# A change to a kernel

A Trainium2 kernel in raw Bass. Each change is traced through the code before it is run; then its result is given, and at the end why.

## The inputs

From the reference program:

~~~python
D_MODEL = 1024
BATCH = 1
SEQ = 256
DEPTH = 1
HEAD_DIM = 64
A_GROUPS = 4
A_WIDTH = A_GROUPS * HEAD_DIM
CHUNK = 128
B_HEADS = 6
B_WIDTH = B_HEADS * HEAD_DIM
DIL_PAIRS = ((128, 1), (512, 4), (2048, 16))
C_HEADS_PER_GROUP = 2
C_GROUPS = len(DIL_PAIRS)
C_HEADS = C_GROUPS * C_HEADS_PER_GROUP
C_WIDTH = C_HEADS * HEAD_DIM
C_DILATIONS = tuple(d for (w, d) in DIL_PAIRS for _ in range(C_HEADS_PER_GROUP))
N_OFFSETS = DIL_PAIRS[0][0] // DIL_PAIRS[0][1] + 1
MIX_WIDTH = A_WIDTH + B_WIDTH + C_WIDTH
IN_WIDTH = 2 * A_WIDTH + 3 * B_WIDTH + 3 * C_WIDTH
Q_BLOCK = 128
D_FF = 2816
CONV_WIDTH = 3
ROPE_THETA = 10000.0
EPS = 1e-6
N_MOD = 6
DEPTH_2 = 2
GRID_W = 64
N_HEADS = 16
N_KV_HEADS = 4
HEAD_DIM_2 = D_MODEL // N_HEADS
GROUP = N_HEADS // N_KV_HEADS
ATTN_QKV = N_HEADS * HEAD_DIM_2 + 2 * N_KV_HEADS * HEAD_DIM_2
GLA_HEADS = 4
GLA_DK = D_MODEL // 2 // GLA_HEADS
GLA_DV = D_MODEL // GLA_HEADS
GLA_QK = GLA_HEADS * GLA_DK
GLA_V = GLA_HEADS * GLA_DV
def setup_inputs(seed=0):
    out = dict(first_inputs(seed))
    for name, value in second_inputs(seed + 1).items():
        if name != "x":
            out[name + "_2"] = value
    return out
def setup_inputs(seed=0):
    import zlib
    import numpy as np
    out = dict(_drawn_inputs(seed))
    spreads = {}
    factors = {'g_sgu': 3.627,
     'conv_b': 2.971,
     'attn_q_norm_2': 8.0,
     'attn_k_norm_2': 6.744,
     'gla_b_gate_2': 3.091,
     'gla_out_norm_2': 3.114}
    for name, (base, spread) in spreads.items():
        noise = np.random.default_rng([zlib.crc32(name.encode()), seed]).standard_normal(out[name].shape)
        drawn = base * np.exp(spread * noise) if base else spread * noise
        out[name] = __import__('jax').numpy.asarray(drawn.astype(out[name].dtype))
    for name, factor in factors.items():
        out[name] = (out[name] * factor).astype(out[name].dtype)
    return out
~~~

## The kernel

This version passes the check below. Parts that the changes do not touch are left out, as marked.

~~~python
from contextlib import ExitStack
import numpy as np
import concourse.bass as bass
from concourse import mybir
ALU = mybir.AluOpType
ACT = mybir.ActivationFunctionType
AX = mybir.AxisListType
F32 = mybir.dt.float32
F32R = mybir.dt.float32r
P = 128
D = 1024
S = 256
KT = D // P
# ... lines 14 to 20 left out
CHUNK = KT * S
RAW_SLOTS = 4
SPLIT_SLOTS = 3
SP3 = 3 * P
ADA_BANK = 7
IN_BANKS = range(3)
MAGIC = 12582912.0
TWO_PI = (6.28125, 0.0019350051879882812, 3.0199159819e-07)
PI_BELOW = 3.1415925
# ... lines 30 to 35 stand in the diff
GLA = [12, 0, 1, 2, 3, 4, 5, 6, 7, 8, 9, 10, 11]
CONST_W = {
    "ident": P, "ones": P, "inv_freq": 1, "eps": 1, "one": 1, "ada_pick": 2, "ada_all": 1, "rope_swap": P, "tail": P, "tail_all": P, "before": P, "window": 3 * SP3, "upto": P,
    "axial_cos": S, "axial_sin": S, "head_mean": P,
    "head_pick": 2, "after": S, "twice": S, "scan_fwd": S, "scan_bwd": S,
# ... lines 41 to 48 left out
ROWS = [
    {"c": 8},
    {"b_ada": 48, "g_mix": 8, "g_ffn": 8, "g_final": 8, "g_sgu": 2},
# ... lines 52 to 87 left out
    out["after"], out["twice"] = np.tile(k > q, (1, TT)), np.tile(1.0 + (k == q), (1, TT))
# ... lines 89 to 97 left out
def weight_stream():
    ada = [("ada", p, q) for p in range(2, 6) for q in range(4)]
# ... lines 100 to 118 left out
STREAM = weight_stream()
LOAD_OF = {key: n for n, key in enumerate(STREAM)}
SPLITS = [key for key in STREAM if key[0] != "ada"]
SPLIT_OF = {key: n for n, key in enumerate(SPLITS)}
def schedule():
    ada = [("ada", p, q) for p in range(2, 6) for q in range(4)]
    s = [("setup",), ("ada", 1, 0), ("ada", 1, 1), ("turn_x",), ("rows", 1), ("ada", 1, 2), ("root", 0), ("ada", 1, 3),
         ("quarters", 0), ("mod", 1), ("gains", 0), ("total", 0), ("shift", 0), ("normed", 0), ("round", 0),
         ("shift", 1), ("round_low", 0), ("mod", 0, 0), ("first", 0), ("shift", 2), ("in_part", 0), ("shift", 3), ("in_part", 1),
         ("mod", 0, 1), ("first", 1), ("in_part", 2), ("in_part", 3)]
    extra = {0: [("angles",)], 1: [("rope", 0), ("rope", 1)], 2: [("rope", 2), ("rope", 3)], 3: [("rope", 4), ("rope", 5), ("w_sp",)],
# ... lines 130 to 135 left out
             10: [("stick_b", 4), ("stick_b", 5), ("win_c", 0), ("win_c", 1), ("split", 1, 0), ("split", 1, 1),
                  ("stick_c", 0), ("win_c", 2), ("win_c", 3), ("win_d", 0), ("stick_c", 1), ("split", 1, 2),
                  ("win_c", 4), ("win_c", 5), ("win_d", 1), ("split", 1, 3), ("stick_c", 2), ("mod", 3),
                  ("win_d", 2), ("split", 1, 4), ("split", 1, 5), ("split", 1, 6), ("split", 1, 7)]}
    extra[5].append(("mod", 2))
    for n in range(11):
# ... lines 142 to 148 stand in the diff
        s += [("ff_up", i)] if i < FF_STEPS else []
        s += [("mod", 5), ("gains", 3)] if i == 1 else []
        s += [("down", "down", i - 1)] if i > 0 else []
    s += [("add_down", "down"), ("unscaled", 3)] + [("squares", 2, n) for n in range(4)]
# ... lines 153 to 202 left out
def build(nc, a, out, known):
    marks, banks, counts, sems = {}, {}, {}, {}
    ctx = ExitStack()
    with ctx:
# ... lines 207 to 212 left out
        def mark(name, *event, by=1):
            counts[name] = counts.get(name, 0) + by
            assert (name, *event) not in marks, (name, event)
            marks[(name, *event)] = (name, counts[name])
            return sem(name), by
# ... lines 218 to 220 left out
        def at(*event):
            name, value = (event[0], 1) if known is None else known[0][event]
            return sem(name), value
        raw = sb("raw", [P, RAW_SLOTS, CHUNK])
# ... lines 225 to 229 left out
        mod = sb("mod", [P, 48])
        gain = sb("gain", [P, 4, KT])
        c_rep = sb("c_rep", [P, KT, 32])
        ada = sb("ada", [P, 2, D])
# ... lines 234 to 253 left out
        def cst(name):
            o, w = CONST_AT[name]
            return const[:, o:o + w]
        def col(name, i=0, n=1):
            return cols[:, COL_AT[name] + i:COL_AT[name] + i + n]
# ... lines 259 to 266 left out
        def take(pe, *job):
            if job[0] == "in":
                b = IN_BANKS[ring["chunks"] % len(IN_BANKS)]
                ring["chunks"] += 1
            else:
                b = ring["set"][ring["n"] % len(ring["set"])]
                ring["n"] += 1
            if b in ring["last"]:
                pe.wait_ge(*evacuated(*ring["last"][b]))
            ring["last"][b] = job
            banks[job] = b
            return psum[b]
        def bank(*job):
            return psum[0 if known is None else known[1][job]]
# ... lines 281 to 321 left out
        def wview(buf, slot, kt):
            return buf[:, slot, :].rearrange("p (k c) -> p k c", k=kt)
# ... lines 324 to 331 left out
        def landed(n):
            return at(f"raw_landed{n % RAW_SLOTS}", n)
        block = ctx.enter_context(nc.Block())
        @block.sync
        def _(sp):
# ... lines 337 to 394 left out
            def load_const(part):
                o, n = CONST_PARTS[part]
                sp.dma_start(const[:, o:o + n], a["const"][:, o:o + n]).then_inc(*mark(f"{part}_landed", 0, by=16))
            def load_rest():
                sp.dma_start(pos_i[:, :], a["positions"].broadcast_to([P, S])).then_inc(*mark("pos_landed", 0, by=16))
                load_const("rope_const")
            def load_mixers():
                load_const("more_const")
                sp.dma_start(w_sp_r, a["w_sp"][0].rearrange("g t s -> t g s")).then_inc(*mark("w_sp_landed", 0, by=16))
            def load_b_sp():
                for g in range(4):
                    sp.dma_start(b_sp_b[64 * (g % 2):64 * (g % 2) + 64, g // 2, :],
                                 a["b_sp"][0, g:g + 1, :].broadcast_to([64, P])).then_inc(*mark("b_sp_landed", g, by=16))
            between = {LOAD_OF[("ada", 1, 3)]: lambda: load_rows(1), LOAD_OF[("in", 1)] + 1: load_rest, LOAD_OF[("in", 2)] + 1: load_mixers,
                       LOAD_OF[("in", 3)]: lambda: load_rows(2), LOAD_OF[("in", 3)] + 1: lambda: load_rows(3),
                       LOAD_OF[("in", 4)]: lambda: load_rows(4), LOAD_OF[("in", 5)]: load_b_sp,
                       LOAD_OF[("gate", 4)]: lambda: load_const("late_const")}
            load_rows(0)
            load_const("const")
            for n, key in enumerate(STREAM):
                if n in between:
                    between[n]()
                if n >= RAW_SLOTS:
                    old = STREAM[n - RAW_SLOTS]
                    if old[0] == "ada":
                        sp.wait_ge(*at("ada_added", *old[1:]))
                    else:
                        sp.wait_ge(*at("w_lo", SPLIT_OF[old]))
                slot = n % RAW_SLOTS
                if key[0] == "wo":
                    t, c0 = key[1] // 2, 512 * (key[1] % 2)
                    w = a["attn_w_o_2"][0][:, c0:c0 + 512].rearrange("(t e j p) c -> t e p j c", t=2, e=2, j=4)
                    for e in range(2):
                        event = (n,) if e else (n, "part", e)
                        sp.dma_start(wview(raw, slot, 4)[HD * e:HD * e + HD, :, :], w[t, e])\
# ... lines 430 to 432 left out
                for j, (c0, src) in enumerate(parts):
                    dst = wview(raw, slot, kt)[:, :, c0:c0 + src.shape[2]]
                    event = (n,) if j == len(parts) - 1 else (n, "part", j)
                    sp.dma_start(dst, src).then_inc(*mark(f"raw_landed{slot}", *event, by=16))
            for t in range(TT):
                sp.wait_ge(*at("y_right", t))
                sp.dma_start(out[0, t * P:(t + 1) * P, 512:D], y_rows[:, t, 512:D])\
                    .then_inc(*mark("out_landed", t, by=16))
            sp.wait_ge(*at("out_landed", TT - 1))
            sp.wait_ge(*at("out_left_landed", TT - 1))
        @block.scalar
        def _(act):
            done = {"hi": 0}
            def weights_upto(n):
                while done["hi"] <= min(n, len(SPLITS) - 1):
                    m = done["hi"]
                    r = LOAD_OF[SPLITS[m]]
                    act.wait_ge(*landed(r))
                    if m >= SPLIT_SLOTS:
                        act.wait_ge(*at("chunk_used", m - SPLIT_SLOTS))
                    act.activation(chunk(w_hi, m % SPLIT_SLOTS, SPLITS[m]), chunk_raw(r % RAW_SLOTS, SPLITS[m]),
                                   ACT.Copy).then_inc(*mark("w_hi", m))
# ... lines 455 to 457 left out
            def high(idx, k, src, func=ACT.Copy, **kw):
# ... lines 459 to 469 left out
                act.activation(tiles(idx, k)[0], src, func, **kw).then_inc(*mark("high", idx, k))
# ... lines 471 to 481 left out
            def quarters(i):
                act.wait_ge(*at("job", "quarter", i))
                n = 2 if i == 2 else 1
                act.activation(work[:, 0:n, :].rearrange("p n s -> p (n s)"), bank("quarter", i)[:, 0:n * S], ACT.Copy)\
                    .then_inc(*mark("act_read", "quarter", i))
# ... lines 487 to 498 left out
            def total(i):
                act.wait_ge(*at("job", "sum", i))
                act.activation(rstd[:, :], bank("sum", i)[:, 0:S], ACT.Ln, scale=1.0 / (32 * D), bias=cst("eps"))\
                    .then_inc(*mark("act_read", "sum", i))
                act.wait_ge(*at("act_read", "sum", i))
                act.activation(rstd[:, :], rstd[:, :], ACT.Exp, scale=-0.5).then_inc(*mark("rstd", i))
            def copy(job, dst, func=ACT.Copy, **kw):
                act.wait_ge(*at("job", *job))
                act.activation(dst, bank(*job)[:, 0:S], func, **kw).then_inc(*mark("act_read", *job))
            def setup():
                act.dma_start(x_rows, a["x"][0].rearrange("(t p) c -> p t c", p=P)).then_inc(*mark("x_landed", 0, by=16))
                act.wait_ge(*at("cols", 0))
                act.activation(c_rep[:, :, :], col("c", 0, KT).rearrange("p (k o) -> p k o", o=1).broadcast_to([P, KT, 32]),
# ... lines 512 to 518 stand in the diff
                    act.activation(ada[:, p % 2, 0:512], bank("ada", p)[:, :], ACT.Copy).then_inc(*mark("act_read", "ada", p))
            def shift(c):
                if c % 2 == 1:
                    act.wait_ge(*at("ada_added", 0, c))
# ... lines 523 to 528 stand in the diff
                    act.activation(x_t[:, 2 * j:2 * j + 2, :], bank("x", j)[:, :].rearrange("p (k s) -> p k s", k=2),
                                   ACT.Copy).then_inc(*mark("act_read", "x", j))
                    for k in (2 * j, 2 * j + 1):
                        same(("x_new", 0, k), ("act_read", "x", j))
            def angles():
# ... lines 534 to 536 left out
            def root(i):
# ... lines 538 to 542 left out
            def round_first(n):
                weights_upto(n)
            def first(c):
                act.wait_ge(*at("dve_read", "mod", 0, c))
                for k in range(4 * c, 4 * c + 4):
                    act.wait_ge(*at("normed", 0, k))
                    high(0, k, y_t[:, k, :], ACT.Identity, bias=mod[:, k:k + 1])
            def scaled(i):
                for k in range(KT):
                    act.wait_ge(*at("normed", i, k))
# ... lines 553 to 584 left out
            def stick_a(h):
# ... lines 586 to 590 left out
                act.activation(stick(h), stick(h), ACT.Ln, bias=cst("one")).then_inc(*mark("stick_act", h, 2))
            def stick_b(h):
                act.wait_ge(*at("stick_tail", h))
                act.activation(stick(h), bank("stick", h)[:, 0:SP3], ACT.Exp).then_inc(*mark("act_read", "stick", h))
# ... lines 595 to 605 left out
            def win_c(h):
                act.wait_ge(*at("job", "win_t", h))
                act.activation(win_pt(h), bank("win_t", h)[:, 0:SP3], ACT.Copy).then_inc(*mark("act_read", "win_t", h))
            def project(kind, n):
                ahead((kind, n))
            def ff_up(i):
                if i == 1:
                    act.wait_ge(*at("ada_added", 5, 3))
# ... lines 614 to 650 left out
            def q_a(t):
# ... lines 652 to 660 left out
                act.activation(q_sq[:, t % 2, :], bank(*job)[:, 0:S], ACT.Square).then_inc(*mark("act_read", *job))
# ... lines 662 to 664 left out
            def k_b(t):
                act.wait_ge(*at("job", "k_mean", t))
                act.activation(k_rms[:, t, :], bank("k_mean", t)[:, 0:S], ACT.Ln, bias=cst("eps"))\
                    .then_inc(*mark("act_read", "k_mean", t))
                act.wait_ge(*at("act_read", "k_mean", t))
# ... lines 670 to 680 left out
            def att_exps(t):
# ... lines 682 to 684 left out
                for n in range(2):
                    for q in range(TT):
                        j = TT * n + q
                        act.activation(att_p[:, 2 * (t % 2) + n, q, :], bank("att", t, n)[:, q * S:(q + 1) * S], ACT.Exp,
                                       scale=q_mean[:, q, 2 * t + n:2 * t + n + 1], bias=pair_small(t, 1)[:, j:j + 1],
                                       accum_out=pair_small(t, 2)[:, j:j + 1])\
                            .then_inc(*(mark("act_read", "att", t, n) if q else mark("att_exp", t, n)))
            def att_b(t):
                for n in range(2):
# ... lines 694 to 696 left out
                    act.activation(att_pt[:, 2 * (t % 2) + n, :, :],
                                   bank("att_t", t, n)[:, :].rearrange("p (k s) -> p k s", k=TT), ACT.Copy)\
                        .then_inc(*mark("act_read", "att_t", t, n))
# ... lines 700 to 703 left out
            def mlp_up(layer, i, m=0):
# ... lines 705 to 723 left out
            def gla(n, m=0):
# ... lines 725 to 731 left out
            def silu(j):
                act.wait_ge(*at("dve_read", "gla", 9 + j // 2, j % 2))
                act.activation(gr[:, j, :], gr[:, j, :], ACT.Silu).then_inc(*mark("gla_gate", j))
            def gate(h):
# ... lines 736 to 738 left out
                for n in range(2):
                    act.activation(work[:, n, :], bank("logit", h)[:, n * S:(n + 1) * S], ACT.Abs,
                                   bias=col("b_gate", 4 * n + h)).then_inc(*mark("gate_abs", h, n))
# ... lines 742 to 744 left out
                act.activation(work[:, 0:2, :], work[:, 0:2, :], ACT.Ln, bias=cst("one")).then_inc(*mark("gate_ln", h))
# ... lines 746 to 751 left out
            def mix(h):
# ... lines 753 to 755 left out
                act.activation(pair[:, h % 2, :, :], bank("pair_fwd", h)[:, :].rearrange("p (t s) -> p t s", t=TT),
                               ACT.Copy).then_inc(*mark("act_read", "pair_fwd", h))
# ... lines 758 to 764 left out
            def head_root(h):
# ... lines 766 to 768 left out
                act.activation(work[:, h, :], bank("gla_sum", h)[:, 0:S], ACT.Ln, scale=1.0 / S, bias=cst("eps"))\
                    .then_inc(*mark("act_read", "gla_sum", h))
                act.wait_ge(*at("act_read", "gla_sum", h))
# ... lines 772 to 774 left out
            def finish():
                act.wait_ge(*at("w_lo", len(SPLITS) - 1))
                for t in range(TT):
# ... lines 778 to 789 left out
                        .then_inc(*mark("last_rstd", t))
                    act.wait_ge(*at("last_rstd", t))
                    act.wait_ge(*at("weighted", t, 0))
                    act.activation(y_rows[:, t, 0:512], weighted[:, t, 0:512], ACT.Identity, scale=small[:, 72 + t:73 + t])\
                        .then_inc(*mark("y_left", t))
# ... lines 795 to 801 stand in the diff
                     "project": project, "heads_out": heads_out, "ff_up": ff_up, "down": down, "qkv": qkv, "q_a": q_a,
                     "sums": sums, "k_a": k_a, "k_b": k_b, "values": values, "q_scale": q_scale, "att_exps": att_exps, "att_b": att_b,
                     "att_y": att_y, "mlp_up": mlp_up, "mlp_act": mlp_act, "gla": gla, "gla_in": gla_in, "gate": gate, "mix": mix,
                     "mixed": mixed, "down_rows": down_rows, "head_root": head_root, "finish": finish}
            for step in schedule():
                if step[0] in steps:
                    steps[step[0]](*step[1:])
        @block.vector
        def _(dve):
            done = {"lo": 0}
            def weights_lo_upto(n):
                while done["lo"] <= min(n, len(SPLITS) - 1):
                    m = done["lo"]
                    key = SPLITS[m]
                    r = LOAD_OF[key]
                    dve.wait_ge(*landed(r))
# ... lines 818 to 835 left out
            def gla(n, m=0):
                if m == 0:
                    ahead(("gla", n))
            def mlp_up(layer, i, m=0):
# ... lines 840 to 854 left out
            def sums():
# ... lines 856 to 859 left out
                dve.tensor_tensor(spare[:, 1, :], spare[:, 0, :], rstd[:, :], ALU.add).then_inc(*mark("log_both", 0))
# ... lines 861 to 883 left out
            def setup():
                columns(0)
            def angles():
# ... lines 887 to 896 left out
                dve.tensor_scalar(angle[:, 5, :], angle[:, 5, :], -MAGIC, None, ALU.add).then_inc(*mark("reduce", 3))
# ... lines 898 to 910 left out
            def mask_w_sp():
                dve.wait_ge(*at("more_const_landed", 0))
                for g in range(4):
                    dve.wait_ge(*at("job", "w_sp", 0))
                    dve.tensor_tensor(w_sp_t[:, g, :], bank("w_sp", 0)[:, g * P:(g + 1) * P], cst("upto"), ALU.mult)\
                        .then_inc(*(mark("dve_read", "w_sp", 0) if g == 3 else mark("w_sp_masked", g)))
            def modulation(p, q=None):
                if q is not None:
                    dve.wait_ge(*at("job", "mod", 0, q))
                    dve.tensor_tensor(mod[:, 4 * q:4 * q + 4], bank("mod", 0, q)[:, 0:4], col("b_ada", 4 * q, 4), ALU.add)\
                        .then_inc(*mark("dve_read", "mod", 0, q))
                    return
                dve.wait_ge(*at("job", "mod", p))
                sums = mod[:, KT * p:KT * p + KT].rearrange("p (h b) -> p b h", h=2)
                bias = col("b_ada", KT * p, KT).rearrange("p (h b) -> p b h", h=2)
                if p == 1:
                    dve.wait_ge(*at("cols", 1))
# ... lines 928 to 937 stand in the diff
                    dve.scalar_tensor_tensor(out=gain[:, 0, :], in0=mod[:, 8:16], scalar=1.0, in1=col("g_mix", 0, KT),
                                             op0=ALU.add, op1=ALU.mult).then_inc(*mark("gains", 0))
                elif n == 1:
                    dve.wait_ge(*at("dve_read", "mod", 2))
                    dve.tensor_scalar(gain[:, 2, :], mod[:, 16:24], 1.0, None, ALU.add).then_inc(*mark("gains", 1))
                elif n == 2:
                    dve.wait_ge(*at("dve_read", "mod", 4))
                    dve.scalar_tensor_tensor(out=gain[:, 1, :], in0=mod[:, 32:40], scalar=1.0,
                                             in1=col("g_ffn", 0, KT), op0=ALU.add, op1=ALU.mult)\
                        .then_inc(*mark("gains", 2))
                else:
                    dve.wait_ge(*at("dve_read", "mod", 5))
                    dve.tensor_scalar(gain[:, 3, :], mod[:, 40:48], 1.0, None, ALU.add).then_inc(*mark("gains", 3))
                    dve.wait_ge(*at("gains", 3))
            def normed(i, k):
                dve.scalar_tensor_tensor(out=y_t[:, k, :], in0=x_t[:, k, :], scalar=gain[:, i, k:k + 1],
                                         in1=rstd[:, :], op0=ALU.mult, op1=ALU.mult).then_inc(*mark("normed", i, k))
            def all_normed(i):
                dve.wait_ge(*at("rstd", i))
                dve.wait_ge(*at("gains", 2 * i))
                for k in range(KT):
                    normed(i, k)
            def round_low(n):
# ... lines 961 to 966 left out
            def first(c):
                for k in range(4 * c, 4 * c + 4):
                    low_of_scaled(0, k)
            def scaled(i):
                dve.wait_ge(*at("rstd", i))
                dve.wait_ge(*at("gains", 2 * i))
# ... lines 973 to 977 left out
            def rope(t):
                dve.wait_ge(*at("job", "rope", t))
# ... lines 980 to 986 left out
                dve.tensor_tensor(work[:, 1, :], bank("rope", t)[:, 0:S], angle[:, 0, :], ALU.mult)\
                    .then_inc(*mark("dve_read", "rope", t))
                dve.wait_ge(*at("dve_read", "rope", t))
                dst = cq_t[:, t, :] if t < 3 else ck_t[:, t - 3, :]
                dve.tensor_tensor(dst, work[:, 0, :], work[:, 1, :], ALU.add).then_inc(*mark("roped", t, 2))
            def v_norm():
                dve.wait_ge(*at("act_read", "in", IN_V, 1))
# ... lines 994 to 1003 left out
            def gate_mix():
                dve.wait_ge(*at("b_sp_landed", 3))
                for m in range(2):
                    dve.wait_ge(*at("job", "gated", m))
                    if m == 0:
                        dve.wait_ge(*at("low", 0, KT - 1))
                        dve.wait_ge(*at("act_read", "in", IN_U, 1))
                    dve.scalar_tensor_tensor(out=blocks3(work[:, 4 + m, :]), in0=blocks3(bank("gated", m)[:, 0:S]),
                                             scalar=col("g_sgu", m),
                                             in1=b_sp_b[:, m:m + 1, :].broadcast_to([P, TT, P]),
                                             op0=ALU.mult, op1=ALU.add).then_inc(*mark("dve_read", "gated", m))
# ... lines 1015 to 1021 left out
            def stick_a(h):
                dve.wait_ge(*at("stick_act", h, 2))
                dve.scalar_tensor_tensor(out=stick(h), in0=bank("stick", h)[:, 0:SP3], scalar=0.0, in1=stick(h),
                                         op0=ALU.max, op1=ALU.add).then_inc(*mark("stick_soft", h))
                dve.wait_ge(*at("stick_soft", h))
                dve.tensor_tensor(diag(stick(h)), diag(stick(h)), before(), ALU.mult).then_inc(*mark("stick_masked", h))
            def stick_b(h):
                dve.wait_ge(*at("act_read", "stick", h))
# ... lines 1030 to 1077 left out
            def project(kind, n):
                i = NEXT_NORM[kind]
                ahead((kind, n), 2 if n >= 2 else 1)
                for m in range(2):
                    k = 2 * n + m
                    dve.wait_ge(*at("job", kind, n, m))
                    if kind == "out":
                        if k == 0:
                            dve.wait_ge(*at("gains", 1))
# ... lines 1087 to 1124 left out
            def mlp_act(layer, i):
                if (layer, i) == (0, 1):
                    dve.memset(ada[:, 0, :], 0.0).then_inc(*mark("w_gate_zero", 0))
# ... lines 1128 to 1164 left out
            def turn(dst, src, *event):
# ... lines 1166 to 1171 left out
                dve.stream_shuffle(swapped, src, AXIAL_PAIRS).then_inc(*mark("turn_swapped", *event))
                dve.tensor_tensor(own, src, both("axial_cos"), ALU.mult).then_inc(*mark("turn_cos", *event))
# ... lines 1174 to 1177 left out
                dve.tensor_tensor(dst, own, swapped, ALU.add).then_inc(*mark(*event))
# ... lines 1179 to 1205 left out
            def att_a(t):
                if t >= 2:
                    dve.wait_ge(*at("act_read", "att", t - 2, 1))
# ... lines 1209 to 1219 left out
            def att_scale(t):
                dve.wait_ge(*at("act_read", "att", t, 1))
# ... lines 1222 to 1255 left out
            def gate(h):
# ... lines 1257 to 1270 left out
                dve.tensor_tensor_scan(work[:, 5, ::-1], cst("scan_bwd")[:, ::-1], work[:, 3, ::-1], 0.0,
                                       ALU.mult, ALU.add).then_inc(*mark("gate_sum", h, 1))
# ... lines 1273 to 1279 left out
            def keys(h):
                dve.wait_ge(*at("decay", h, 1))
                dve.wait_ge(*at("dve_read", "gla", 4, 1))
# ... lines 1283 to 1299 left out
            def mix(h):
                dst = pair[:, h % 2, :, :].rearrange("p t s -> p (t s)").rearrange("p (n c) -> p n c", c=P)[:, 0:4:3, :]
                dve.wait_ge(*at("act_read", "pair_fwd", h))
# ... lines 1303 to 1306 left out
                dve.tensor_tensor(dst, dst, blocks3(cst("twice")), ALU.mult).then_inc(*mark("paired", h))
# ... lines 1308 to 1322 left out
            def finish():
                dve.wait_ge(*at("g_last_landed", 0))
                for t in range(TT):
                    for half in range(2):
                        r = slice(512 * half, 512 * half + 512)
                        dve.wait_ge(*at("last_square", t, half))
                        if half == 0:
                            dve.tensor_scalar(small[:, 68 + t:69 + t], small[:, 64 + t:65 + t], 1.0 / D, EPS, ALU.mult, ALU.add)\
                                .then_inc(*mark("last_bias", t))
                        dve.tensor_tensor(weighted[:, t, r], sum_rows(t, half)[:, :], g_last[:, r], ALU.mult)\
                            .then_inc(*mark("weighted", t, half))
                    dve.wait_ge(*at("weighted", t, 1))
                    dve.wait_ge(*at("last_rstd", t))
# ... lines 1336 to 1342 stand in the diff
                     "project": project, "ff_up": ff_up, "mlp_act": mlp_act, "add_down": add_down, "q_b": q_b, "q_turn": q_turn,
                     "k_a": k_a, "k_b": k_b, "k_c": k_c, "att_a": att_a, "att_scale": att_scale,
                     "att_y": att_y, "gla_in": gla_in, "gate": gate, "keys": keys, "mix": mix,
                     "mixed": mixed, "head_norm": head_norm, "head_gate": head_gate, "down_rows": down_rows, "finish": finish}
            for step in schedule():
                if step[0] in steps:
                    steps[step[0]](*step[1:])
        @block.tensor
        def _(pe):
            seen = set()
            first_sums = []
            def operand(idx, k):
                if (idx, k) not in seen:
                    seen.add((idx, k))
# ... lines 1357 to 1420 left out
            def setup():
                pe.wait_ge(*at("const_landed", 0))
                turn_rows(0)
            def turn_x():
                pe.wait_ge(*at("x_landed", 0))
                for j in range(4):
                    dst = take(pe, "x", j)
                    for kk in range(2):
                        for t in range(TT):
                            k = 2 * j + kk
                            ins = pe.transpose(dst[:, kk * S + t * P:kk * S + t * P + P],
                                               x_rows[:, t, k * P:k * P + P], cst("ident"))
                    ins.then_inc(*mark("job", "x", j))
            def turn_w_sp():
                pe.wait_ge(*at("w_sp_landed", 0))
                dst = take(pe, "w_sp", 0)
                for g in range(4):
# ... lines 1438 to 1443 stand in the diff
                    if ADA_BANK in ring["last"]:
                        pe.wait_ge(*evacuated(*ring["last"][ADA_BANK]))
                    ring["last"][ADA_BANK] = ("ada", p)
                    banks[("ada", p)] = ADA_BANK
                    pe.wait_ge(*at("c_act", 0))
                pe.wait_ge(*landed(r))
                src = wview(raw, r % RAW_SLOTS, 2)
                for kk in range(2):
                    for half in range(2):
                        g = 32 * (2 * kk + half)
                        ins = pe.matmul(dst[g:g + 32, :], c_rep[:, 2 * q + kk, :], src[:, kk, 512 * half:512 * half + 512],
                                        start=(q == 0), stop=(q == 3), skip_group_check=True)
                ins.then_inc(*mark("ada_added", p, q))
            def shift(c):
                r, half = LOAD_OF[("ada", 0, c)], c // 2
                dst = psum[ADA_BANK]
                if c % 2 == 0:
                    pe.wait_ge(*(at("act_read", "ada", 1) if c == 0 else at("act_read", "ada", 0, 0)))
                    ring["last"][ADA_BANK] = ("ada", 0, half)
                    banks[("ada", 0, half)] = ADA_BANK
                pe.wait_ge(*landed(r))
                src = wview(raw, r % RAW_SLOTS, 4)
                for k in range(4):
                    ins = pe.matmul(dst[32 * k:32 * k + 32, :], c_rep[:, 4 * (c % 2) + k, :], src[:, k, :], start=(c % 2 == 0),
                                    stop=(c % 2 == 1), skip_group_check=True)
                ins.then_inc(*mark("ada_added", 0, c))
            def modulation(p, q=None):
                if q is not None:
                    pe.wait_ge(*at("act_read", "ada", 0, q))
                    dst = take(pe, "mod", 0, q)
                    for b in range(4):
                        ins = pe.matmul(dst[:, b:b + 1], ada[:, 0, 512 * q + b * P:512 * q + (b + 1) * P], cst("ada_all"),
# ... lines 1476 to 1490 stand in the diff
                def low_part(m, tiles):
                    for k in tiles:
                        ins = crossed(first_sums[m], wview(w_lo, slot, KT)[:, k, m * P:m * P + P], h_hi[:, k, :], k == KT - 1)
                    return ins
                if c == 0:
                    first_sums.extend(take(pe, *key, m)[:, 0:S] for m in range(2))
# ... lines 1497 to 1500 left out
                for k in (2 * c, 2 * c + 1):
                    operand(0, k)
                    for m in range(2):
                        high_by_both(first_sums[m], wview(w_hi, slot, KT)[:, k, m * P:m * P + P],
# ... lines 1505 to 1513 left out
            def rope(t):
                if t == 0:
                    pe.wait_ge(*at("rope_const_landed", 0))
                pe.wait_ge(*at("act_read", "in", t // 2, t % 2))
                pe.matmul(take(pe, "rope", t)[:, 0:S], cst("rope_swap"), cqk[:, t, :], start=True, stop=True)\
                    .then_inc(*mark("job", "rope", t))
# ... lines 1520 to 1530 left out
            def stick_a(h):
                if h % 2:
                    return
                pe.wait_ge(*at("act_read", "in", 5, 1))
# ... lines 1535 to 1560 left out
            def stick_c(m):
                dst = take(pe, "stick_o", m)
                pe.wait_ge(*at("stick_weight", 2 * m + 1))
                pe.wait_ge(*at("act_read", "in", 10, 1))
# ... lines 1565 to 1585 left out
            def win_d(m):
                dst = take(pe, "win_o", m)
                pe.wait_ge(*at("act_read", "win_t", 2 * m + 1))
                values_out(dst, m, 6 * HD, (win_pt(2 * m), win_pt(2 * m + 1))).then_inc(*mark("job", "win_o", m))
            def project(kind, n):
# ... lines 1591 to 1617 left out
            def mlp_up(layer, i, m=None):
# ... lines 1619 to 1714 left out
            def heads_out(q, half):
# ... lines 1716 to 1719 left out
                def high_part(o):
                    b = 4 + o // 2
                    first = q < 2 and half == 0 and o % 2 == 0
# ... lines 1723 to 1779 left out
            def sums():
                pe.wait_ge(*at("act_read", "quarter", 2))
                dst = take(pe, "sum", 2)
                for n in range(2):
                    ins = pe.matmul(dst[:, n * S:(n + 1) * S], cst("ones"), work[:, n, :], start=True, stop=True,
                                    skip_group_check=True)
                ins.then_inc(*mark("job", "sum", 2))
            def total(i):
                if i not in (4, 6):
                    factor(i)
            def factor(i):
                pe.wait_ge(*at("act_read", "quarter", i))
# ... lines 1792 to 1794 left out
            def r_cols(i):
                pe.wait_ge(*(at("rstd_both", 3) if i == 3 else at("rstd", i)))
                dst, src = take(pe, "r_cols", i), (rstd_x if i == 3 else rstd)
# ... lines 1798 to 1801 left out
            def q_b(c):
                dst = take(pe, "q_mean", c)
                for e in range(2):
                    t = 2 * c + e
                    pe.wait_ge(*at("act_read", "qkv", 2 + t // 2, t % 2))
# ... lines 1807 to 1833 left out
            def att_o(t):
                pe.wait_ge(*at("act_read", "att_t", t, 1))
                pe.wait_ge(*at("act_read", "qkv", V_CHUNK, 1))
                dst = take(pe, "att_o", t)
                for n in range(2):
                    g = 2 * (t // 4) + n
                    for k in range(TT):
                        ins = pe.matmul(dst[HD * n:HD * n + HD, 0:S], v2[:, k, g * HD:g * HD + HD],
                                        att_pt[:, 2 * (t % 2) + n, k, :], start=(k == 0), stop=(k == TT - 1),
                                        skip_group_check=True)
                ins.then_inc(*mark("job", "att_o", t))
            def gla(n, m=None):
# ... lines 1846 to 1848 left out
                    feature_tile(6, ("gla", n), m)
# ... lines 1850 to 1852 left out
                    project_chunk(6, ("gla", n), token_tile if 5 <= n < 9 else feature_tile)
            def logits(pair_of):
                if pair_of == 0:
                    pe.wait_ge(*at("w_gate_landed", 3, 1))
                    pe.wait_ge(*at("dve_read", "gla", 0, 0))
# ... lines 1858 to 1866 left out
            def mix(h):
# ... lines 1868 to 1874 left out
                for t in range(TT):
                    ins = pe.matmul(bwd[:, t * P:t * P + P], ke[:, h, 1, t * P:t * P + P],
                                    qe[:, h, 1, t * P:t * P + P], start=True, stop=True, skip_group_check=True)
                ins.then_inc(*mark("job", "pair_bwd", h))
            def mixed(h):
                pe.wait_ge(*at("paired", h))
                pe.wait_ge(*at("act_read", "gla", 8, 1))
                for m in range(2):
                    dst = take(pe, "gla_o", h, m)
# ... lines 1884 to 1886 left out
                    ins.then_inc(*mark("job", "gla_o", h, m))
            def head_sum(h):
                dst = take(pe, "gla_sum", h)[:, 0:S]
                for m in range(2):
                    pe.wait_ge(*at("gla_square", h, m))
# ... lines 1892 to 1898 stand in the diff
                     "mlp_up": mlp_up, "down": down, "reserve": reserve, "heads_out": heads_out, "add_down": add_down,
                     "qkv": qkv, "q_b": q_b, "k_b": k_b,
                     "sums": sums, "quarters": quarters, "total": total, "r_cols": r_cols, "att_a": att_a, "att_b": att_b, "att_o": att_o,
                     "gla": gla, "logits": logits, "mix": mix, "mixed": mixed, "head_sum": head_sum,
                     "down_rows": down_rows, "x_rows": x_into_sums}
            for step in schedule():
                if step[0] in steps:
                    steps[step[0]](*step[1:])
    return marks, banks
_INS = ['x', 'c', 'positions', 'w_ada', 'b_ada', 'g_mix', 'w_in', 'g_sgu', 'w_sp', 'b_sp', 'w_out', 'g_ffn', 'w_up',
# ... lines 1909 to 1925 left out
~~~

## The check

Each version is built for the chip and then run in the instruction-level simulator with its race detector on. The run must end, and the outputs must be finite and agree with the reference within bounds. A version can fail by a data race, a semaphore race, a deadlock, NaN or inf, wrong values, a read of memory that it has not written, or a refusal by the build. The simulator fills memory that was never written with NaN and refuses most reads of bytes that still belong to an earlier tile. The race detector takes semaphore waits and drains, with what follows from them, as order. Queue order serves between TensorE's matmuls and transposes, except in the row-tile case below; on another engine it does not order a compute instruction's write after an earlier compute instruction's read, whatever the distance. It also counts as data races, when nothing orders them, two engines on one PSUM bank and 32-partition quadrant, reads included; two matmuls from different row tiles of one tiling mode into one bank and quadrant; and two Pool instructions in which different Q7 cores both read or both write the same 16 partitions, the cores being counted from each operand's start partition. A wait on an engine's compute instruction covers its earlier compute instructions. Most reads of SBUF or PSUM bytes last written under another tensor's name are refused, padding included.

## Change 1, to the kernel above

~~~diff
--- before.py
+++ after.py
@@ -30,6 +30,7 @@
 IN_COLS = [1664, 1920, 2176, 512, 768, 1024, 0, 256, 1280, (1536, 2432), 2560]
 IN_U, IN_V = 6, 7
 ADA_BESIDE = [0, 1, 1, 2, 1, 1, 1, 1, 2, 1, 1]
+ON_DVE = (4,)
 K_CHUNK, V_CHUNK = 0, 1
 EARLY = 2
 AXIAL_PAIRS = [(lane + 16) % 32 for lane in range(32)]
@@ -142,7 +143,7 @@
         s.append(("in", n))
         s += [ada.pop(0) for _ in range(ADA_BESIDE[n])]
         s += extra.get(n, [])
-    s += [("gains", 1), ("project", "out", 0), ("project", "out", 1), ("project", "out", 2), ("mod", 4),
+    s += [("gains", 1), ("project", "out", 0), ("fold", 4), ("project", "out", 1), ("project", "out", 2), ("mod", 4),
           ("project", "out", 3), ("gains", 2), ("ada", 5, 0), ("root", 1), ("quarters", 1), ("ada", 5, 1), ("total", 1), ("ada", 5, 2),
           ("scaled", 1), ("ada", 5, 3)]
     for i in range(FF_STEPS + 1):
@@ -512,7 +513,7 @@
                                ACT.Silu).then_inc(*mark("c_act", 0))
                 act.preload_act_table_set("natural_log_exp_and_others")
             def ada_sums(p, q):
-                if q == 3:
+                if q == 3 and p not in ON_DVE:
                     act.wait_ge(*at("ada_added", p, 3))
                     if p > 1:
                         act.wait_ge(*(at("job", "mod", 0, 1) if p == 2 else at("job", "mod", p - 2)))
@@ -523,6 +524,9 @@
                     o = 512 * (c // 2)
                     act.activation(ada[:, 0, o:o + 512], bank("ada", 0, c // 2)[:, :], ACT.Copy)\
                         .then_inc(*mark("act_read", "ada", 0, c // 2))
+            def fold(p):
+                act.wait_ge(*at("job", "fold", p))
+                act.activation(ada[:, p % 2, 0:S], bank("fold", p)[:, 0:S], ACT.Copy).then_inc(*mark("act_read", "fold", p))
             def turn_x():
                 for j in range(4):
                     act.wait_ge(*at("job", "x", j))
@@ -795,7 +799,7 @@
                     act.wait_ge(*at("y_left", t))
                     act.dma_start(out[0, t * P:(t + 1) * P, 0:512], y_rows[:, t, 0:512])\
                         .then_inc(*mark("out_left_landed", t, by=16))
-            steps = {"setup": setup, "ada": ada_sums, "turn_x": turn_x, "angles": angles, "root": root, "round": round_first, "shift": shift, "first": first, "scaled": scaled,
+            steps = {"setup": setup, "ada": ada_sums, "fold": fold, "turn_x": turn_x, "angles": angles, "root": root, "round": round_first, "shift": shift, "first": first, "scaled": scaled,
                      "split": split, "silu": silu, "unscaled": unscaled,
                      "squares": squares, "quarters": quarters, "total": total, "in": take_in, "v_norm": v_norm,
                      "stick_a": stick_a, "stick_b": stick_b, "win_a": win_a, "win_b": win_b, "win_c": win_c,
@@ -928,10 +932,33 @@
                     dve.tensor_tensor(sums, bank("mod", p)[:, 0:KT].rearrange("p (b h) -> p b h", h=2), bias, ALU.add)\
                         .then_inc(*mark("dve_read", "mod", p))
                     return
+                if p in ON_DVE:
+                    folded = bank("mod", p)[:, 0:S:32].rearrange("p (b g) -> p g b", g=4)
+                    dve.tensor_tensor(mod[:, KT * p:KT * p + KT].rearrange("p (g b) -> p g b", b=2), folded,
+                                      col("b_ada", KT * p, KT).rearrange("p (g b) -> p g b", b=2), ALU.add)\
+                        .then_inc(*mark("dve_read", "mod", p))
+                    return
                 groups = bank("mod", p)[:, 0:512:32].rearrange("p (b k h) -> p b h k", k=2, h=2)
                 dve.tensor_reduce(sums, groups, AX.X, ALU.add).then_inc(*mark("mod_summed", p))
                 dve.wait_ge(*at("mod_summed", p))
                 dve.tensor_tensor(sums, sums, bias, ALU.add).then_inc(*mark("dve_read", "mod", p))
+            def ada_step(p, q):
+                if p not in ON_DVE:
+                    return
+                r, total = LOAD_OF[("ada", p, q)], ada[:, p % 2, :]
+                dve.wait_ge(*landed(r))
+                if q == 0:
+                    dve.wait_ge(*at("c_act", 0))
+                    dve.wait_ge(*at("job", "mod", p - 2))
+                for kk in range(2):
+                    k, src = 2 * q + kk, wview(raw, r % RAW_SLOTS, 2)[:, kk, :]
+                    if k == 0:
+                        ins = dve.tensor_scalar(total, src, c_rep[:, 0, 0:1], None, ALU.mult)
+                    else:
+                        dve.wait_ge(*(at("ada_added", p, q - 1) if kk == 0 else at("ada_half", p, q)))
+                        ins = dve.scalar_tensor_tensor(out=total, in0=src, scalar=c_rep[:, k, 0:1], in1=total,
+                                                       op0=ALU.mult, op1=ALU.add)
+                    ins.then_inc(*(mark("ada_added", p, q) if kk else mark("ada_half", p, q)))
             def gains(n):
                 if n == 0:
                     dve.wait_ge(*at("dve_read", "mod", 1))
@@ -1336,7 +1363,7 @@
                     dve.tensor_scalar(y_rows[:, t, 512:D], weighted[:, t, 512:D], small[:, 72 + t:73 + t], None, ALU.mult)\
                         .then_inc(*mark("y_right", t))
             steps = {"setup": setup, "rows": columns, "angles": angles, "w_sp": mask_w_sp, "in": take_in, "down": down, "qkv": qkv,
-                     "gla": gla, "mlp_up": mlp_up, "mod": modulation, "gains": gains, "normed": all_normed, "round_low": round_low, "first": first, "scaled": scaled, "rope": rope,
+                     "gla": gla, "mlp_up": mlp_up, "mod": modulation, "ada": ada_step, "gains": gains, "normed": all_normed, "round_low": round_low, "first": first, "scaled": scaled, "rope": rope,
                      "v_norm": v_norm, "gate_mix": gate_mix, "stick_a": stick_a, "stick_b": stick_b,
                      "stick_c": stick_c, "win_a": win_a, "win_b": win_b, "win_d": win_d, "split": split,
                      "unscaled": unscaled, "sums": sums, "r_cols": r_cols, "rescale": rescale, "heads_out": heads_out,
@@ -1438,6 +1465,8 @@
                     ins = pe.transpose(dst[:, g * P:(g + 1) * P], w_sp_r[:, g, :], cst("ident"))
                 ins.then_inc(*mark("job", "w_sp", 0))
             def ada_step(p, q):
+                if p in ON_DVE:
+                    return
                 r = LOAD_OF[("ada", p, q)]
                 dst = psum[ADA_BANK]
                 if q == 0:
@@ -1476,15 +1505,22 @@
                                         start=True, stop=True)
                     ins.then_inc(*mark("job", "mod", 0, q))
                     return
-                pe.wait_ge(*at("act_read", "ada", p))
+                pe.wait_ge(*(at("act_read", "fold", p) if p in ON_DVE else at("act_read", "ada", p)))
                 dst = take(pe, "mod", p)
-                for b in range(4):
+                for b in range(2 if p in ON_DVE else 4):
                     sums = ada[:, p % 2, b * P:(b + 1) * P]
                     if p == 1:
                         ins = pe.matmul(dst[:, 2 * b:2 * b + 2], sums, cst("ada_pick"), start=True, stop=True)
                     else:
                         ins = pe.transpose(dst[:, b * P:(b + 1) * P], sums, cst("ident"))
                 ins.then_inc(*mark("job", "mod", p))
+            def fold(p):
+                pe.wait_ge(*at("ada_added", p, 3))
+                dst = take(pe, "fold", p)
+                for g in range(4):
+                    ins = pe.matmul(dst[32 * g:32 * g + 32, 0:S], cst("ones")[:, 0:32], ada[:, p % 2, g * S:g * S + S],
+                                    start=True, stop=True, skip_group_check=True)
+                ins.then_inc(*mark("job", "fold", p))
             def in_part(c):
                 key = ("in", 0)
                 slot = weights(key)
@@ -1892,7 +1928,7 @@
                     ins = pe.matmul(dst, cst("ones"), gla_sq[:, 2 * (h % 2) + m, :], start=(m == 0), stop=(m == 1))
                 ins.then_inc(*mark("job", "gla_sum", h))
             steps = {"setup": setup, "rows": turn_rows, "turn_x": turn_x, "w_sp": turn_w_sp, "ada": ada_step, "shift": shift, "in_part": in_part,
-                     "mod": modulation,
+                     "mod": modulation, "fold": fold,
                      "in": take_in, "rope": rope,
                      "gate_mix": gate_mix, "stick_a": stick_a, "stick_b": stick_b, "stick_c": stick_c,
                      "win_a": win_a, "win_c": win_c, "win_d": win_d, "project": project, "ff_up": ff_up,
~~~

### Trace

1. Hunks in order.
- `ON_DVE = (4,)`: a new constant.
- `schedule()`: adds `("fold", 4)` after `("project","out",0)`.
- ScalarE `ada_sums`: skips p=4, so its wait on `ada_added` and its mark of `act_read, ada, 4` go.
- ScalarE `fold`: copies `bank("fold",4)[:, 0:256]` into `ada[:, 0, 0:256]`.
- ScalarE `steps`: registers `fold`.
- VectorE `modulation`: a new branch reads eight strided columns of bank mod 4 into `mod[:, 32:40]`.
- VectorE `ada_step`: new. It reads `raw` and `c_rep`, writes `ada[:, 0, :]`, and marks `ada_half` and `ada_added`.
- VectorE `steps`: registers `ada`.
- TensorE `ada_step`: returns for p=4, so bank 7 is not used there.
- TensorE `modulation`: two transposes instead of four, waiting on `act_read, fold`.
- TensorE `fold`: four matmuls of `ones` into one ring bank, then `job, fold`.
- TensorE `steps`: registers `fold`.

2. Arithmetic. The DVE forms total[p, col] = sum over k=0..7 of c_rep[p,k,0] * w[k*128+p, col], with k = 2q+kk. For q=0, kk=0 it is a `tensor_scalar` mult, and afterwards mult then add into `total`. The fold sums over partitions: for g=0 columns 0..255 go to PSUM rows 0..31, and for g=3 columns 768..1023 go to rows 96..127. Is `ones` really 1.0? `total` uses scale 1/(32*D) on 32-fold replicated rows and `head_root` uses 1/S for a 256-wide head, so the values fit 1.0.

3. Layout of the result. Transpose b puts ada[j, b*128+r] at dst[r, b*128+j]. Columns 0:256:32 are j=0,32,64,96 for b=0, then the same for b=1, hence `(b g)` with g=4. The feature is g*256+b*128+r, tile 2g+b, and the destination `(g b)` with b=2 matches. The bias uses the same view. The values would be right.

4. Operand legality. `scalar_tensor_tensor` has two SBUF tensors starting at partition 0 and a [P,1] scalar at partition 0, so no quadrant mismatch arises. The `fold` matmuls have M=32 outputs at partitions 0, 32, 64 and 96 with K=128: column tiles of one row tile, which may share a bank on disjoint partitions. Each output is 256 fp32, or 1 KiB, within one bank. ScalarE reads PSUM and writes SBUF. These are legal.

5. Is `ada[:, 0, :]` free when the DVE starts? The cumulative `ADA_BESIDE` counts are 0,1,2,4,5,6,7,8,10,11,12, so (4,0) comes after `in 8`, and `extra[5]` holds `("mod", 2)`. `dve.wait_ge(*at("job", "mod", p - 2))` covers the transposes that read slot 0 for p=2. In-place trips wait on `ada_half` or the previous `ada_added`. The ScalarE `fold` overwrites columns 0:256 after `job, fold`, which follows the matmuls that read them. The buffer order is closed, provided that each wait means what its name says.

6. That condition is the next question: what semaphore value does each `ada_added` event have? `mark` does `counts[name] = counts.get(name, 0) + by` and stores `(name, counts[name])`, returning `sem(name)`. The count and the semaphore are keyed by name alone; no engine enters. Before the change only TensorE marked `ada_added`, in its `ada_step` and `shift`, so trace order equalled run order. Now VectorE marks it too: `mark("ada_added", p, q) if kk else mark("ada_half", p, q)`.

7. Numbers. The bodies appear in the order sync, scalar, vector, tensor. VectorE therefore numbers (4,0)..(4,3) as 1..4. TensorE then continues: (1,0)=5, (1,1)=6, (1,2)=7, (1,3)=8, then shift 0 = 9, and so on. `at` hands out `known[0][event]`, which is these numbers.

8. First trips at run time. TensorE executes ada (1,0)..(1,3) once the loads land. Each increments by 1, so the semaphore reaches at most 4. ScalarE at `("ada",1,3)` executes `act.wait_ge(*at("ada_added", p, 3))`, a wait for 8.

9. Can anything else supply increments 5 to 8? TensorE's fifth increment is shift 0, and that runs `at("act_read", "ada", 1)` first; this event is marked by the ScalarE copy that stands behind the wait for 8. TensorE meets the same block earlier in its queue, at `mod 1`, through `at("act_read", "ada", p)`. VectorE's increments need `job, mod, 2`, which TensorE issues far later, and VectorE itself stops at `dve.wait_ge(*at("job", "mod", p))` for p=1. SyncE, when it reuses a slot that held an early ada load, waits for at least 5 on the same semaphore. The cycle is ScalarE waiting on TensorE and VectorE increments that all wait on ScalarE.

10. Does the outcome hang on the order in which the bodies are traced? Suppose TensorE were numbered first: its marks for p=1,0,2,3,5 number 20, so (4,0)=21 and (4,3)=24. VectorE at (4,1), kk=0, waits for 21. By then TensorE has given 16 and VectorE one, 17 in all. TensorE's (5,0) stands after `fold 4`, which waits for 24. That order stalls too.

11. Could this show as a semaphore race sooner? With the printed order the smallest `ada_added` wait before the stall is 5, and no more than 4 increments arrive, all from TensorE. No early wait is met by a wrong increment. The bodies of `sem` and `same` lie among omitted lines, but `mark` passes `sem` only the name.

12. Remaining places. TensorE's fold takes a ring bank through `take`, which waits for the last evacuation. The lines inside `evacuated` are left out; both ScalarE's `act_read, fold` and VectorE's `dve_read, mod` exist for the new jobs. The ScalarE `p > 1` wait protected the slot for p=4, and VectorE's wait replaces it.

13. Weighing. The algebra and the buffer ordering trace clean. The shared `ada_added` counter is certain on every schedule and is met at the first ScalarE modulation copy, before any new arithmetic runs. The forecast is a hang: ScalarE is expected to wait for 8 with the semaphore at 4. A report of a semaphore race over two incrementing engines is the lesser possibility.

Verdict before the run: it deadlocks (chance of passing: 3 in 100).

### Result

The version deadlocked.

~~~text
DeadlockException: Deadlock detected!
simulate(): machine quiescent with 11 timeline(s) still parked — deadlock:
  Core 0: PE waits for ACT, ACT waits for PE.
  Core 0: PE is stuck at I-4278 (EventSemaphore, just before kernel.py:1513): act_read (Sem125) is 4 and must be >= 5. ACT I-457 (Activation, kernel.py:520) would add 1, but ACT is stuck at it; 111 more instructions would add to it.
  Core 0: ACT is stuck at I-457 (Activation, kernel.py:520): ada_added (Sem107) is 4 and must be >= 8. PE I-4291 (Matmult, kernel.py:1496) would add 1, but comes 11 instructions after I-4278, where PE is stuck; 19 more instructions would add to it.
  Core 0: DVE is stuck at I-2037 (EventSemaphore, just before kernel.py:932): job (Sem124) is 7 and must be >= 8. PE I-4282 (Matmult, kernel.py:1513) would add 1, but comes 4 instructions after I-4278, where PE is stuck; 293 more instructions would add to it.
  Core 0: PL is stuck at I-12167 (EventSemaphore): barrier_Pool_Activation_PE_DVE_SP_gather (
~~~

## Trying a fix

Steps 6 to 9 found it: ACT at kernel.py:520 sees `ada_added` at 4 and needs 8, PE lacks `act_read` 5, and DVE lacks `job` 8. The repair must give the DVE sums their own counter and point all three consumers, SyncE, TensorE `fold` and VectorE, to it.

~~~diff
--- before.py
+++ after.py
@@ -418,5 +418,7 @@
                 if n >= RAW_SLOTS:
                     old = STREAM[n - RAW_SLOTS]
-                    if old[0] == "ada":
+                    if old[0] == "ada" and old[1] in ON_DVE:
+                        sp.wait_ge(*at("ada_dve", *old[1:], 1))
+                    elif old[0] == "ada":
                         sp.wait_ge(*at("ada_added", *old[1:]))
                     else:
@@ -956,8 +958,8 @@
                         ins = dve.tensor_scalar(total, src, c_rep[:, 0, 0:1], None, ALU.mult)
                     else:
-                        dve.wait_ge(*(at("ada_added", p, q - 1) if kk == 0 else at("ada_half", p, q)))
+                        dve.wait_ge(*(at("ada_dve", p, q - 1, 1) if kk == 0 else at("ada_dve", p, q, 0)))
                         ins = dve.scalar_tensor_tensor(out=total, in0=src, scalar=c_rep[:, k, 0:1], in1=total,
                                                        op0=ALU.mult, op1=ALU.add)
-                    ins.then_inc(*(mark("ada_added", p, q) if kk else mark("ada_half", p, q)))
+                    ins.then_inc(*mark("ada_dve", p, q, kk))
             def gains(n):
                 if n == 0:
@@ -1516,5 +1518,5 @@
                 ins.then_inc(*mark("job", "mod", p))
             def fold(p):
-                pe.wait_ge(*at("ada_added", p, 3))
+                pe.wait_ge(*at("ada_dve", p, 3, 1))
                 dst = take(pe, "fold", p)
                 for g in range(4):
~~~

`ada_added` is again marked by TensorE alone, so (1,3) is 4. `ada_dve` counts eight chained DVE instructions and replaces `ada_half`, so no semaphore is added. Two risks remain: a left-out line may ask for `ada_added` of p=4, and VectorE now waits for ada loads, whose slots may need a `w_lo` that stands later in its own queue; the order in `weight_stream` is left out. A pass is more likely than not. Chance of passing: 72 in 100.

The patched version passed the check.

The pass confirms the forecast: with `ada_dve` the counts can be met in this build. It clears both risks raised over left-out lines, another request for `ada_added` of p=4 and a `w_lo` needed from later in VectorE's own queue. The patch cures the fault, keeps the sums on VectorE and adds no order. The try did not say that the message is cut in its Pool line. A simulator pass settles nothing about a chip.

## Why change 1 failed

The deciding rule comes from `mark` and `at`: a wait for count n stands for its event only if the n increments that it counts can all arrive without it, in any order among themselves, and every increment that it did not count is ordered after the wait or after those that it counted. Before the change TensorE alone marked `ada_added`, so its queue order gave this. In change 1 the wait for 8 counts VectorE's four increments, which cannot arrive before it is passed. A chip would hang too (not run): its engines are tied only by semaphores, and the debugging page of the Trainium skill lists unsatisfiable waits as a cause of hangs.

The trace in hindsight. The forecast before the first run was right, and by the real cause; steps 6 to 8 decided it. Step 9's block of TensorE at `mod 1` is the wait I-4278. The message counts I-4291 plus 19 further increments, 20 in all, which equals TensorE's remaining 16 and VectorE's 4.

The result settles step 11's doubt about a semaphore race, and step 13's lesser possibility: the deadlock was reported. Step 10's other build order was not run. Step 12 rested on the left-out body of `evacuated`; the patched version keeps those fold accesses and passes.

To carry over. When a step moves to another engine but keeps its event name, renumber that name's events in build order and compare with the order in which increments can arrive at run time; start with the earliest wait on the name.
